# A change to a kernel

A Trainium2 kernel in Tile. Each change is traced through the code before it is run; then its result is given, and at the end why.

## The inputs

From the reference program:

~~~python
D_MODEL = 1024
BATCH = 1
SEQ = 1024
DEPTH = 2
GRID_W = 64
CTX_LEN = 256
Q_BLOCK = 128
ROPE_BASE = 10000.0
LN_EPS = 1e-5
RMS_EPS = 1e-6
DEEPNORM_ALPHA = (2.0 * DEPTH) ** 0.25
DEEPNORM_BETA = (8.0 * DEPTH) ** -0.25
DA_HEADS = 4
DA_QK = 64
DA_V = 128
DA_WIDTH = DA_HEADS * DA_V
DA_SCALE = DA_QK ** -0.5
MLA_HEADS = 8
MLA_Q_RANK = 256
MLA_KV_RANK = 128
MLA_NOPE = 64
MLA_ROPE = 32
MLA_V = 64
MLA_WIDTH = MLA_HEADS * MLA_V
MLA_SCALE = (MLA_NOPE + MLA_ROPE) ** -0.5
ML_HEADS = 4
ML_DH = 128
ML_WIDTH = ML_HEADS * ML_DH
ML_CONV = 5
ML_CHUNK = 128
NA_HEADS = 8
NA_DH = 64
NA_WIDTH = NA_HEADS * NA_DH
NA_ROWS = 8
NA_COLS = 16
NA_SCALE = NA_DH ** -0.5
EVEN_WIDTH = DA_WIDTH + MLA_WIDTH
ODD_WIDTH = ML_WIDTH + NA_WIDTH
EVEN_SPLIT = [DA_HEADS * DA_QK] * 4 + [DA_WIDTH, MLA_Q_RANK, MLA_KV_RANK, MLA_ROPE, EVEN_WIDTH]
ODD_SPLIT = [2 * ML_WIDTH, ML_WIDTH, ML_WIDTH, 4 * ML_HEADS, NA_WIDTH, NA_WIDTH, NA_WIDTH, ODD_WIDTH]
EVEN_IN = sum(EVEN_SPLIT)
def setup_inputs(seed: int = 0) -> dict:
    key = jax.random.key(seed)
    ks = iter(jax.random.split(key, 32))
    def nrm(shape, scale):
        return jax.random.normal(next(ks), shape, F32) * scale
    d = D_MODEL
    return {
        'x': nrm((BATCH, SEQ, d), 1.0),
        'c': nrm((BATCH, d), 1.0),
        'ctx': nrm((BATCH, CTX_LEN, d), 1.0),
        'c_ctx': nrm((d,), 1.0),
        'ada_w': nrm((DEPTH, d, 3 * d), d ** -0.5),
        'ada_b': nrm((DEPTH, 3 * d), 0.02),
        'ln_g': 1.0 + nrm((DEPTH, d), 0.01),
        'ln_b': nrm((DEPTH, d), 0.01),
        'ev_w_in': nrm((N_EVEN, d, EVEN_IN), d ** -0.5),
        'ev_b_in': nrm((N_EVEN, EVEN_IN), 0.01),
        'da_lambda': nrm((N_EVEN, 4, DA_QK), 0.1),
        'da_subln_g': 1.0 + nrm((N_EVEN, DA_V), 0.01),
        'mla_q_norm_g': 1.0 + nrm((N_EVEN, MLA_Q_RANK), 0.01),
        'mla_kv_norm_g': 1.0 + nrm((N_EVEN, MLA_KV_RANK), 0.01),
        'mla_w_uq': nrm((N_EVEN, MLA_Q_RANK, MLA_HEADS * (MLA_NOPE + MLA_ROPE)), MLA_Q_RANK ** -0.5),
        'mla_w_ukv': nrm((N_EVEN, MLA_KV_RANK, MLA_HEADS * (MLA_NOPE + MLA_V)), MLA_KV_RANK ** -0.5),
        'ev_w_out': nrm((N_EVEN, EVEN_WIDTH, d), EVEN_WIDTH ** -0.5 * DEEPNORM_BETA),
        'od_w_in': nrm((N_ODD, d, ODD_IN), d ** -0.5),
        'od_b_in': nrm((N_ODD, ODD_IN), 0.01),
        'ml_conv_w': nrm((N_ODD, ML_CONV, 2 * ML_WIDTH), ML_CONV ** -0.5),
        'ml_conv_b': nrm((N_ODD, 2 * ML_WIDTH), 0.01),
        'ml_f_bias': jnp.linspace(3.0, 6.0, ML_HEADS, dtype=F32) + nrm((N_ODD, 2, ML_HEADS), 0.01),
        'ml_norm_g': 1.0 + nrm((N_ODD, ML_WIDTH), 0.01),
        'na_rpb': nrm((N_ODD, NA_HEADS, 2 * NA_ROWS - 1, 2 * NA_COLS - 1), 0.02),
        'od_w_out': nrm((N_ODD, ODD_WIDTH, d), ODD_WIDTH ** -0.5 * DEEPNORM_BETA),
    }
def setup_inputs(seed=0):
    import zlib
    import numpy as np
    out = dict(_drawn_inputs(seed))
    spreads = {}
    factors = {'ada_b': 6.656,
     'ln_g': 4.048,
     'ln_b': 4.136,
     'ev_b_in': 8.0,
     'da_lambda': 7.164,
     'da_subln_g': 29.278,
     'mla_q_norm_g': 8.0,
     'mla_kv_norm_g': 8.0,
     'mla_w_uq': 4.413,
     'od_b_in': 8.0,
     'ml_conv_w': 4.746,
     'ml_conv_b': 64.0,
     'ml_f_bias': 3.529,
     'ml_norm_g': 64.0,
     'na_rpb': 47.964}
    for name, (base, spread) in spreads.items():
        noise = np.random.default_rng([zlib.crc32(name.encode()), seed]).standard_normal(out[name].shape)
        drawn = base * np.exp(spread * noise) if base else spread * noise
        out[name] = jnp.asarray(drawn.astype(out[name].dtype))
    for name, factor in factors.items():
        out[name] = (out[name] * factor).astype(out[name].dtype)
    return out
~~~

## The kernel

This version passes the check below. Parts that the changes do not touch are left out, as marked.

~~~python
import math
from contextlib import ExitStack
import numpy as np
import concourse.bass as bass
import concourse.tile as tile
from concourse import bass_utils, mybir
from concourse._compat import with_exitstack
F32 = mybir.dt.float32
FR = mybir.dt.float32r
AF = mybir.ActivationFunctionType
ALU = mybir.AluOpType
AX = mybir.AxisListType
PSUM = bass.MemoryType.PSUM
DRAM = bass.MemoryType.DRAM
P = 128
D = 1024
KT = D // P
NLAT = 1024
NCTX = 256
NT = NLAT + NCTX
TILES = NT // P
LT = NLAT // P
# ... lines 23 to 26 left out
ODD_IN = 4624
RMS_EPS = 1e-6
LN_EPS = 1e-5
ALPHA = 4.0 ** 0.25
MLA_SCALE = 96.0 ** -0.5
# ... lines 32 to 39 stand in the diff
C_SELB = 258
C_LOW = C_SELB + 256
C_UPP = C_LOW + 128
C_N = C_UPP + 128
def shape_constants():
# ... lines 45 to 65 left out
    for cq in range(16):
        for ty, (c, c0) in enumerate(((cq, 0), (16 + cq, 8), (48 + cq, 32))):
            cs = min(max(c - 8, 0), 48)
# ... lines 69 to 73 left out
def hybrid_kernel(ctx, tc, t, out, dbg=None):
    nc = tc.nc
    V, S, G, T = nc.vector, nc.scalar, nc.gpsimd, nc.tensor
    dma = nc.sync.dma_start
# ... lines 78 to 80 left out
    dram = ctx.enter_context(tc.tile_pool(name="scratch", bufs=1, space=DRAM))
    cst = const.tile([P, C_N], F32, name="cst")
    dma(out=cst, in_=t["cst"])
# ... lines 84 to 94 left out
    s_y = dram.tile([KT, P, NT], F32, name="s_y")
# ... lines 96 to 99 left out
    s_bt = dram.tile([6, P, 8, 384], F32, name="s_bt")
# ... lines 101 to 124 left out
        V.tensor_copy(out=dst, in_=ps[:, :P])
# ... lines 126 to 134 left out
        V.tensor_scalar(out=subgt, in0=vt[0][:, V0["sub"]:V0["sub"] + 1], scalar1=1.0 - (0.8 - 0.6), scalar2=None,
                        op0=ALU.mult)
        G.memset(sil, 0.0)
        S.activation(out=sil[:, :, 0], in_=vt[0][:, 0:8], func=AF.Silu)
        S.activation(out=sil[:, :, 1], in_=vt[0][:, 8:16], func=AF.Silu)
    def ada_load(l, j, pool):
        r = []
        for half in range(2):
# ... lines 143 to 148 left out
        part = pool.tile([P, 512], F32, name="part", bufs=4)
        for half, w in enumerate(ws):
# ... lines 151 to 162 left out
        V.tensor_tensor(out=mods[l][:, f0:f0 + nf, :], in0=ps[:, 0:2 * nf].rearrange("p (f c) -> p f c", c=2),
                        in1=b, op=ALU.add)
# ... lines 165 to 169 left out
        dma(out=bb, in_=t["ada_b"][l:l + 1, 2 * D:3 * D].broadcast_to([2, D]))
# ... lines 171 to 175 left out
        dma(out=s_g[l], in_=bb)
    def split(hi, lo, src):
        G.tensor_copy(out=hi, in_=src)
        G.tensor_tensor(out=lo, in0=src, in1=hi.bitcast(F32), op=ALU.subtract)
    def modulated(l, xt, t0, hi, lo, pool, psum):
        n = len(xt) * P
        c = 0 if t0 < LT else 1
        for k in range(KT):
            ps = psum.tile([P, 512], F32, name="mm")
            for i, x in enumerate(xt):
                T.transpose(ps[:, i * P:(i + 1) * P], x[:, k * P:(k + 1) * P], ident)
            h = pool.tile([P, 512], F32, name="h", bufs=1 if l == 0 else 2)
            S.activation(out=h[:, :n], in_=ps[:, :n], func=AF.Identity,
                         scale=mods[l][:, 8 + k, c:c + 1], bias=mods[l][:, k, c:c + 1])
            V.tensor_copy(out=hi[:, k, :], in_=h[:, :n])
            V.tensor_tensor(out=lo[:, k, :], in0=h[:, :n], in1=hi[:, k, :].bitcast(F32), op=ALU.subtract)
    class Banks:
        def __init__(self, pool, tag, bufs):
            self.pool, self.tag, self.bufs = pool, tag, bufs
        def tile(self, shape, dt, name):
            return self.pool.tile(shape, dt, name=self.tag, bufs=self.bufs)
    ring = [ctx.enter_context(space(name="wring", bufs=1)), None]
    turn = [0]
    def weights(src, n, scale=1.0):
        src = src if isinstance(src, list) else [src]
        pool = ring[turn[0] % 2]
# ... lines 202 to 231 stand in the diff
            self.start()
            return self.queue.pop(0)
    def product(ps, ahi, alo, bhi, blo, nk=KT):
# ... lines 235 to 240 left out
    def evac(out_, in_, share=(1, 1)):
        evac_turn[0] += 1
        if evac_turn[0] % sum(share) < share[0]:
            S.copy(out=out_, in_=in_)
        else:
            V.tensor_copy(out=out_, in_=in_)
    def parts(pool, ps, rows, n, scale=1.0):
        hi = pool.tile([P, 512], FR, name="eh", bufs=2)[0:rows, :n]
        lo = pool.tile([P, 512], FR, name="el", bufs=2)[0:rows, :n]
        S.activation(out=hi, in_=ps, func=AF.Copy, scale=scale)
        V.scalar_tensor_tensor(out=lo, in0=ps, scalar=scale, in1=hi.bitcast(F32), op0=ALU.mult, op1=ALU.subtract)
        return hi.bitcast(F32), lo.bitcast(F32)
    def keys_of(tt):
        k0 = 0 if tt < LT else LT
        return k0, NT - k0 * P
    class Task:
        def __init__(self, eng, cost, emit, after, take, give):
            self.eng, self.cost, self.emit = eng, cost, emit
            self.after, self.take, self.give = [a for a in after if a is not None], list(take), list(give)
            self.end = None
    class Plan:
        def __init__(self, **buffers):
# ... lines 263 to 270 stand in the diff
            for a in task.after:
                if a.end is None:
                    return None
                t0 = max(t0, a.end + (0.0 if a.eng_used == eng else HOP))
            for b in set(task.take):
                n = task.take.count(b)
                if len(self.buffers[b]) < n:
                    return None
                t0 = max(t0, sorted(self.buffers[b])[n - 1] + HOP)
            return t0
        def run(self, depth=160):
            left = self.tasks
            self.tasks = []
            while left:
                best = None
# ... lines 286 to 294 stand in the diff
                    self.buffers[b].remove(min(self.buffers[b]))
                task.end = t0 + cost
                task.eng_used = eng
                self.free[eng] = task.end
                for b in task.give:
                    self.buffers[b].append(task.end)
                task.emit({"V": V, "A": S, "G": G, "P": T, "D": nc.sync}[eng])
    def on_vector(n):
        return 0.07 + n / 960
    def on_scalar(n, act=True):
        return (0.15 if act else 0.06) + n / 1200
    def copy_by(eng):
        return eng.copy if eng is S else eng.tensor_copy
    class Unit:
        def operands(self, pool):
            self.pool = pool
            o = pool.tile([P, 8, NT], FR, name="o")
            return [[o[:, 2 * i + a, :] for a in range(2)] for i in range(4)]
    class Differential(Unit):
        def __init__(self, h):
            self.h = h
        def load(self, pool):
            h = self.h
            r = slice(64 * (h % 2), 64 * (h % 2) + 64)
            self.q, self.kh, self.kl, _ = self.operands(pool)
            for b in range(2):
                for i in range(2):
                    hb = slice(64 * i, 64 * i + 64)
                    dma(out=self.q[b][hb, :].bitcast(F32), in_=s_qk[b][i][h // 2, r, :])
                    dma(out=self.kh[b][hb, :].bitcast(F32), in_=s_qk[2 + b][0][h // 2, r, :])
                    dma(out=self.kl[b][hb, :].bitcast(F32), in_=s_qk[2 + b][1][h // 2, r, :])
            self.v = self.pool.tile([P, TILES, P], F32, name="v")
            dma(out=self.v, in_=s_v[:, h * P:(h + 1) * P].rearrange("(a p) n -> p a n", p=P))
            self.gate = pool.tile([P, NT], F32, name="gt")
            dma(out=self.gate, in_=s_gate[h])
        def order(self):
            return [(tt,) for tt in range(TILES)]
        def plan(self, tt):
            k0, w = keys_of(tt)
            nch = w // P
            x = {}
            def cut(b, n0, nn):
                def emit(_):
                    if n0 == 0:
                        x["s", b] = psb.tile([P, 1536], F32, name="s", bufs=2)
                    s, ql = x["s", b], self.q[b][:, tt * P:(tt + 1) * P]
                    ks = slice(k0 * P + n0, k0 * P + n0 + nn)
                    T.matmul(s[:, n0:n0 + nn], ql, self.kh[b][:, ks], start=True, stop=False)
                    T.matmul(s[:, n0:n0 + nn], ql, self.kl[b][:, ks], start=False, stop=True)
# ... lines 344 to 356 stand in the diff
                V.scalar_tensor_tensor(out=p1[:, :w], in0=p2[:, :w], scalar=ratio, in1=p1[:, :w],
                                       op0=ALU.mult, op1=ALU.add)
            def values(_):
                if tt == 0:
                    self.oo, self.sq = wide("oo", 2), wide("sq", 2)
                x["o"] = o = ptp.tile([P, 512], F32, name="tp")
                for c in range(nch):
                    T.matmul(o[:, :P], self.v[:, k0 + c, :], x["pt"][:, c, :], start=c == 0, stop=c == nch - 1)
            sl = slice(tt * P, (tt + 1) * P)
            def square(_):
                S.activation(out=self.sq[:, sl], in_=x["o"][:, :P], func=AF.Square)
            def gated(_):
                V.tensor_tensor(out=self.oo[:, sl], in0=x["o"][:, :P], in1=self.gate[:, sl], op=ALU.mult)
            ex = []
            for b in range(2):
                last = None
                for n0, nn in key_cuts(w):
# ... lines 374 to 382 stand in the diff
            self.last = plan.add("V", on_vector(P), gated, [o, sq], [], ["tp"])
            if tt == TILES - 1:
                self.finish()
        def finish(self):
            x = {}
            def sums(_):
                x["ms"] = ms = ptp.tile([P, 512], F32, name="tp")
                for tt in range(TILES):
# ... lines 391 to 396 stand in the diff
                V.tensor_scalar(out=rs, in0=rs, scalar1=RMS_EPS, scalar2=None, op0=ALU.add)
            def roots(_):
                rs = x["rs"]
                G.tensor_tensor(out=rs, in0=rs, in1=mhalf[:, 0:TILES], op=ALU.pow)
                G.tensor_tensor(out=rs, in0=rs, in1=self.r1, op=ALU.mult)
            last = plan.add("P", 2.1, sums, [self.last], ["tp"])
            last = plan.add("V", 0.5, means, [last], [], ["tp"])
            last = plan.add("G", 2.0, roots, [last])
            for t0, n in TG:
                def diag(_, t0=t0, n=n):
                    x["dg"] = dg = at.tile([P, 512], F32, name="dg", bufs=1)
                    for i in range(n):
                        G.tensor_scalar(out=dg[:, i * P:(i + 1) * P], in0=ident, scalar1=x["rs"][:, t0 + i:t0 + i + 1],
                                        scalar2=1.0, op0=ALU.mult, op1=ALU.mult)
                def spread(_, t0=t0, n=n):
                    x["ps"] = ps = ptp.tile([P, 512], F32, name="tp")
                    for i in range(n):
                        T.matmul(ps[:, i * P:(i + 1) * P], ones, x["dg"][:, i * P:(i + 1) * P], start=True, stop=True)
# ... lines 415 to 420 left out
                last = plan.add("G", 0.36 * n, diag, [last], ["dg"])
                last = plan.add("P", 0.215 * n, spread, [last], ["tp"], ["dg"])
                last = plan.add("V", on_vector(n * P), store, [last], [], ["tp"])
    class Latent(Unit):
        def __init__(self, p):
            self.p = p
        def load(self, pool):
            p = self.p
            self.qh, self.ql, self.kh, self.kl = [[o[0:96, :] for o in x] for x in self.operands(pool)]
            for a in range(2):
                for i, (q, k) in enumerate(((self.qh, self.kh), (self.ql, self.kl))):
                    dma(out=q[a].bitcast(F32), in_=s_mq[i][2 * p + a])
                    dma(out=k[a][0:64, :].bitcast(F32), in_=s_mk[i][p, 64 * a:64 * a + 64, :])
                    dma(out=k[a][64:96, :].bitcast(F32), in_=s_kr[i])
            self.v = self.pool.tile([P, TILES, P], F32, name="v")
            dma(out=self.v, in_=s_mv[:, p * P:(p + 1) * P].rearrange("(a p) n -> p a n", p=P))
            self.gate = pool.tile([P, NT], F32, name="gt")
            dma(out=self.gate, in_=s_gate[4 + p])
        def order(self):
            return [(tt, a) for tt in range(TILES) for a in range(2)]
        def plan(self, tt, a):
            k0, w = keys_of(tt)
# ... lines 443 to 449 left out
            def cut(n0, nn):
                def emit(_):
# ... lines 452 to 459 left out
            def top(_):
                x["m"] = highest(x["s"], w)
            def exps(_):
                x["p"], x["z"] = exponentials(x["s"], x["m"], w)
            def inverse(_):
                V.reciprocal(out=x["z"], in_=x["z"])
            def scale(_):
                G.tensor_scalar(out=x["p"][:, :w], in0=x["p"][:, :w], scalar1=x["z"], scalar2=1.0,
                                op0=ALU.mult, op1=ALU.mult)
            def values(_):
                x["o"] = o = ptp.tile([P, 512], F32, name="tp")
                for c in range(nch):
                    for b in range(2):
                        T.matmul(o[64 * b:64 * b + 64, :P], self.v[:, k0 + c, b * 64:(b + 1) * 64], pair[b]["pt"][:, c, :],
                                 start=c == 0, stop=c == nch - 1)
            def gated(_):
                i = tt % 2
                if i == 0:
                    self.yy = at.tile([P, 512], F32, name="yy", bufs=2)
                V.tensor_tensor(out=self.yy[:, i * P:(i + 1) * P], in0=x["o"][:, :P], in1=self.gate[:, qsl], op=ALU.mult)
                if i:
                    dma(out=s_y[4 + self.p, :, (tt - 1) * P:(tt + 1) * P], in_=self.yy[:, :2 * P])
# ... lines 482 to 489 stand in the diff
            if a:
                o = plan.add("P", 0.27 * nch, values, pair[0]["moved"] + x["moved"], ["tp"], ["pt", "pt"])
                plan.add("V", on_vector(P), gated, [o], [], ["tp"])
# ... lines 493 to 510 stand in the diff
            dma(out=raw, in_=s_y[:, :, tt * P:(tt + 1) * P].rearrange("k p n -> p k n"))
            V.tensor_copy(out=yh, in_=raw)
            G.tensor_tensor(out=yl, in0=raw, in1=yh.bitcast(F32), op=ALU.subtract)
    attn_stack = ctx.enter_context(ExitStack())
    def columns1(c0, n, scale=1.0):
        return lambda: weights(w_in1[:, c0:c0 + n], n, scale)
    w1 = Ahead([columns1(1024, 264), lambda: weights([w_in1[:, 1288:1536], w_in1[:, 2048:2064]], 264)]
               + [columns1(j * 256, 256) for j in range(4)]
               + [columns1(2064 + j * 256, 256, DA_SCALE) for j in range(2)]
               + [columns1(2576 + j * 256, 256) for j in range(2)] + [columns1(3088 + j * 256, 256) for j in range(2)]
               + [columns1(4112 + j * 256, 256) for j in range(2)] + [columns1(1536 + j * 256, 256) for j in range(2)]
               + [columns1(3600 + j * 256, 256) for j in range(2)])
    with space(name="pa", bufs=1) as pa, space(name="wa", bufs=1) as wa, \
# ... lines 524 to 526 left out
        hhi = pa.tile([P, KT, NT], FR, name="hhi")
        hlo = pa.tile([P, KT, NT], FR, name="hlo")
        rope = pa.tile([P, LT, 192], F32, name="rope")
        vec_rows0(psa)
        with space(name="xin", bufs=1, side="right") as xp, space(name="ada", bufs=1, side="right") as ap:
            part = {}
            def load_x(tg):
                r = []
                for i in range(tg[0], tg[0] + tg[1]):
                    x = xp.tile([P, D], F32, name="xt", bufs=4)
                    src = t["x"][0][i * P:(i + 1) * P, :] if i < LT else t["ctx"][0][(i - LT) * P:(i - LT + 1) * P, :]
                    dma(out=x, in_=src)
                    r.append(x)
                return r
            ws = [ada_load(0, j, ap) for j in (0, 2)]
            part[0], part[2] = [ada_part(w, xp, psa) for w in ws]
            xs = load_x(TG[0])
            ws = [ada_load(0, j, ap) for j in (1, 3)]
            part[1], part[3] = [ada_part(w, xp, psa) for w in ws]
# ... lines 546 to 551 stand in the diff
                modulated(0, xs, TG[g][0], hhi[:, :, gs], hlo[:, :, gs], xp, pst)
                if g < 2:
                    xs = load_x(TG[g + 1])
        with space(name="za", bufs=2) as za:
            def rotate(x, cs, sn, n, half, dst):
                w = 2 * half
                a = za.tile([P, 256], F32, name="ra")[:, :n * w].rearrange("p (n w) -> p n w", w=w)
                V.tensor_tensor(out=a, in0=x, in1=cs, op=ALU.mult)
                b = za.tile([P, 256], F32, name="rb")[:, :n * w].rearrange("p (n w) -> p n w", w=w)
                G.tensor_tensor(out=b[:, :, 0:half], in0=x[:, :, half:w], in1=sn[:, :, 0:half], op=ALU.mult)
                G.tensor_tensor(out=b[:, :, half:w], in0=x[:, :, 0:half], in1=sn[:, :, half:w], op=ALU.mult)
                dst = a if dst is None else dst
                V.tensor_tensor(out=dst, in0=a, in1=b, op=ALU.add)
                return dst
            def rotate_heads(x, tt, base, n, half, dst):
                w = 2 * half
# ... lines 568 to 578 left out
            def conditioning():
                ap, part = cpool, {}
                items = [(0, 4), (0, 5), (1, 0), (1, 1), (1, 2), (1, 3), (1, 4), (1, 5)]
                ws = ada_load(*items[0], ap)
                yield
                for i, (l, j) in enumerate(items):
# ... lines 585 to 591 left out
                    yield
                lrow = ap.tile([P, 4, 64], F32, name="lrow", bufs=1)
                dma(out=lrow, in_=t["da_lambda"][0:1].rearrange("o a d -> o (a d)").broadcast_to([P, 256]))
# ... lines 595 to 598 left out
                S.activation(out=lsum, in_=lsum, func=AF.Exp)
                V.tensor_tensor(out=nlam, in0=lsum[:, 1:2], in1=lsum[:, 0:1], op=ALU.subtract)
# ... lines 601 to 603 left out
                load_rows([("qk", b_in1, 0, 8), ("o", b_in1, 1536, 4), ("qn", b_in1, 2064, 4), ("kn", b_in1, 2576, 4),
                           ("g", b_in1, 3600, 8)] + [(f"w{j}", t["ml_conv_w"][0][j], 0, 8) for j in range(5)]
                          + [("cb", t["ml_conv_b"][0], 0, 8), ("ng", t["ml_norm_g"][0], 0, 4)], V1, vt[1], rows, psa)
                yield
# ... lines 608 to 614 stand in the diff
                bias = bias_of(j * 256, 256)
                for t0, n in TG:
                    tr = []
                    if j < 4:
                        tr = [pst.tile([P, 512], F32, name="tr") for _ in range(2)]
                    for tt in range(t0, t0 + n):
                        ps = psa.tile([P, 512], F32, name="mm")
                        ah, al = tok(tt)
                        product(ps[:, :256], ah, al, lambda k: hi[:, k, :256], lambda k: lo[:, k, :256])
# ... lines 624 to 641 left out
            with space(name="cp", bufs=1, side="right") as cp:
                uq = [cp.tile([P, 2, 768], FR, name=f"uq{i}") for i in range(2)]
                for a in range(3):
                    sl = slice(a * 256, (a + 1) * 256)
                    raw = staging(512).rearrange("p (k n) -> p k n", k=2)
# ... lines 647 to 649 left out
                src = t["mla_w_ukv"][0].rearrange("p (h w) -> p h w", w=P)
                for half in range(2):
# ... lines 652 to 654 left out
                    raw = staging(512).rearrange("p (h w) -> p h w", w=64)
# ... lines 656 to 675 left out
                def compressed(t0, n):
# ... lines 677 to 728 left out
                    for i in range(n):
# ... lines 730 to 747 left out
                        last = (i, z)
                    turned(*last)
                def gate(j):
                    hi, lo = next(w0)
# ... lines 752 to 768 left out
            a0 = attn_stack.enter_context(space(name="a0", bufs=1, side="right"))
            units = [Differential(h) for h in range(4)] + [Latent(p) for p in range(4)]
            units[0].load(a0)
            gate(3)
        if dbg is not None:
            dbg("A", dict(v=s_v, gate=s_gate))
    def key_cuts(w):
        return [(n0, min(512, w - n0)) for n0 in range(0, w, 512)]
    with space(name="a1", bufs=1, side="right") as a1, space(name="at", bufs=1, side="right") as at, \
            space(name="nb", bufs=1) as nb, space(name="pst", bufs=1, space=PSUM) as psb:
        ptp = Banks(psb, "tp", 2)
        def wide(name, bufs=2):
            return at.tile([P, NT], F32, name=name, bufs=bufs)
        def highest(s, w):
# ... lines 783 to 791 stand in the diff
            moved = []
            for c0 in range(0, w // P, 4):
                m = min(4, w // P - c0)
                def group(_, c0=c0, m=m):
                    if c0 == 0:
                        x["pt"] = at.tile([P, TILES, P], F32, name="pt", bufs=4)
                    x["tp", c0] = ps = ptp.tile([P, 512], F32, name="tp")
                    for c in range(m):
                        T.transpose(ps[:, c * P:(c + 1) * P], p()[:, (c0 + c) * P:(c0 + c + 1) * P], ident)
                def move(eng, c0=c0, m=m):
                    copy_by(eng)(out=x["pt"][:, c0:c0 + m, :],
                                 in_=x["tp", c0][:, :m * P].rearrange("p (c q) -> p c q", q=P))
                last = plan.add("P", 0.11 * m, group, [last], ["tp"] + (["pt"] if c0 == 0 else []),
                                ["p"] if c0 + m == w // P else [])
                moved.append(plan.add("AV", (on_scalar(m * P, False), on_vector(m * P)), move, [last], [], ["tp"]))
            return moved
        def bias_tables():
            rp = nb.tile([120, 64], F32, name="rp")
            G.memset(rp, 0.0)
            dma(out=rp[:, 16:47], in_=t["na_rpb"][0].rearrange("h r w -> (h r) w"))
            dma(out=s_rp, in_=rp)
            win = nb.tile([P, 2, 3, 32], F32, name="win")
            dma(out=win, in_=t["win"])
            neg = nb.tile([P, 384], F32, name="neg")
            G.memset(neg, NEG)
            yield
            sk = nb.tile([P, 15, 48], F32, name="sk")
            for cq in range(16):
                dma(out=sk[cq * 8:(cq + 1) * 8], in_=s_rp.rearrange("(h r) w -> h r w", h=8)[:, :, 15 - cq:63 - cq])
                if cq % 2:
                    yield
            for y in range(6):
                dma(out=s_bt[y], in_=neg.unsqueeze(1).broadcast_to([P, 8, 384]))
                yield
            tb = nb.tile([P, 3, 15, 32], F32, name="tb")
            for ty in range(3):
                V.tensor_tensor(out=tb[:, ty], in0=sk[:, :, 16 - 8 * ty:48 - 8 * ty],
                                in1=win[:, 0, ty].unsqueeze(1).broadcast_to([P, 15, 32]), op=ALU.mult)
                V.tensor_tensor(out=tb[:, ty], in0=tb[:, ty],
                                in1=win[:, 1, ty].unsqueeze(1).broadcast_to([P, 15, 32]), op=ALU.add)
            dma(out=s_tb.rearrange("c h y n -> (c h) y n"), in_=tb.rearrange("p y r w -> p y (r w)"))
            yield
            for hf in range(2):
                for ty in range(3):
                    for rq in range(8):
                        r = 8 * hf + rq
                        rs = min(max(r - 4, 0), 8)
                        k0 = rs - 4 * hf
                        r0 = rs - r + 7
                        dma(out=s_bt[3 * hf + ty, rq * 16:(rq + 1) * 16, :, k0 * 32:(k0 + 8) * 32],
                            in_=s_tb[:, :, ty, r0 * 32:(r0 + 8) * 32])
# ... lines 843 to 849 stand in the diff
        def ahead(i, n):
            def emit(_):
                if n % 2 == 0:
# ... lines 853 to 879 stand in the diff
        l = o.l
        with space(name=f"po{l}", bufs=1) as po, space(name=f"pso{l}", bufs=1, space=PSUM) as pso:
            mm, tr = Banks(pso, "mm", 4), Banks(pso, "tr", 4)
            if ln is None:
                ln = [po.tile([P, D], F32, name=k) for k in ("lg", "lb")]
                for k, x in zip(("ln_g", "ln_b"), ln):
                    dma(out=x, in_=t[k][l:l + 1, :].broadcast_to([P, D]))
            o.y.append([po.tile([P, KT, P], FR, name=f"y{x}") for x in "hl"])
            gb = [None]
            def begin(tt):
                if tt % LT == 0:
                    gb[0] = po.tile([P, D], F32, name="gb")
                    dma(out=gb[0], in_=s_g[l, tt // LT:tt // LT + 1, :].broadcast_to([P, D]))
                if tt:
                    o.load(tt)
                r = po.tile([P, D], F32, name="rr", bufs=5)
                dma(out=r, in_=residual(tt))
                return r, po.tile([P, 2, 6], F32, name="st", bufs=2), gb[0]
            def half(tt, j, r, st, gb):
                yh, yl = o.y[tt % 2]
                js = slice(j * 512, (j + 1) * 512)
                ps = mm.tile([P, 512], F32, name="mm")
                product(ps, lambda k: yh[:, k, :], lambda k: yl[:, k, :],
                        lambda k: o.parts[j][0][:, k, :], lambda k: o.parts[j][1][:, k, :])
                gp = po.tile([P, 512], F32, name="gp", bufs=2)
                V.tensor_tensor(out=gp, in0=ps, in1=gb[:, js], op=ALU.mult)
                V.scalar_tensor_tensor(out=r[:, js], in0=r[:, js], scalar=ALPHA, in1=gp, op0=ALU.mult, op1=ALU.add)
                V.bn_stats(out=st[:, j, :], in_=r[:, js])
            def end(tt, r, st, gb):
                mv = po.tile([P, 2], F32, name="mv", bufs=2)
                V.bn_aggr(out=mv, in_=st)
                rs = po.tile([P, 1], F32, name="rs", bufs=2)
                V.tensor_scalar(out=rs, in0=mv[:, 1:2], scalar1=LN_EPS, scalar2=None, op0=ALU.add)
                G.tensor_tensor(out=rs, in0=rs, in1=mhalf[:, 0:1], op=ALU.pow)
                nm = po.tile([P, 1], F32, name="nmo", bufs=2)
                V.scalar_tensor_tensor(out=nm, in0=mv[:, 0:1], scalar=-1.0, in1=rs, op0=ALU.mult, op1=ALU.mult)
                S.activation(out=r, in_=r, func=AF.Identity, scale=rs, bias=nm)
                G.tensor_tensor(out=r, in0=r, in1=ln[0], op=ALU.mult)
                V.tensor_tensor(out=r, in0=r, in1=ln[1], op=ALU.add)
                dma(out=store(tt), in_=r)
                after(tt, r, po, tr)
            first = []
# ... lines 922 to 928 stand in the diff
                    half(tt, 0, *x)
                half(tt, 1, *x)
                end(tt, *x)
    hidden_stack = ctx.enter_context(ExitStack())
    hp = hidden_stack.enter_context(space(name="hid", bufs=1))
    h1 = [[hp.tile([P, KT, 512], FR, name=f"h{i}") for i in range(2)]]
    ready = []
    def hidden(tt, r, pool, psum):
        ready.append(r)
        if len(ready) == 2 and tt < 4:
            o = slice((tt - 1) % 4 * P, (tt % 4 + 1) * P)
            hi, lo = h1[tt // 4]
            modulated(1, ready, tt - 1, hi[:, :, o], lo[:, :, o], pool, psum)
            ready.clear()
    output(out0, TILES,
# ... lines 944 to 1150 left out
    h1.append([hp.tile([P, KT, 512], FR, name=f"h{i}") for i in range(2)])
# ... lines 1152 to 1155 left out
    for key, c0, n, m in (("o", 0, 4, -1.0), ("g", 4, 4, -1.0), ("qn", 8, 4, DA_SCALE)):
        V.tensor_scalar(out=nbias[:, c0:c0 + n], in0=vt[1][:, V1[key]:V1[key] + n], scalar1=m, scalar2=None, op0=ALU.mult)
    def tok(tt):
        hi, lo = h1[tt // 4]
# ... lines 1160 to 1162 left out
        t0, n = tg
# ... lines 1164 to 1172 left out
        def bias_of(c0, n, b, at=0):
# ... lines 1174 to 1219 left out
                        V.tensor_scalar(out=acc[:, d0:d0 + n], in0=zc[:, s0 - 2:s0 - 2 + n], scalar1=col1("w0", f),
                                        scalar2=col1("cb", f), op0=ALU.mult, op1=ALU.add)
# ... lines 1222 to 1278 left out
    with space(name="nf", bufs=1, side="right") as nf, space(name="psf", bufs=1, space=PSUM) as psf:
# ... lines 1280 to 1312 left out
            def __init__(self, h):
                self.h = h
            def load(self):
                p, a = self.h // 2, self.h % 2
                r = slice(64 * a, 64 * a + 64)
                self.q = nf.tile([P, NLAT], FR, name="q", bufs=2)
                self.kh = nf.tile([P, NT], FR, name="kh", bufs=2)
                self.kl = nf.tile([P, NT], FR, name="kl", bufs=2)
                for i in range(2):
                    hb = slice(64 * i, 64 * i + 64)
                    dma(out=self.q[hb, :].bitcast(F32), in_=s_qn[i][p, r, :])
                    dma(out=self.kh[hb, :].bitcast(F32), in_=s_kn[0][p, r, :])
                    dma(out=self.kl[hb, :].bitcast(F32), in_=s_kn[1][p, r, :])
                self.bias = nf.tile([P, 6, 384], F32, name="bt", bufs=2)
                dma(out=self.bias, in_=s_bt[:, :, self.h, :].rearrange("y p n -> p y n"))
                if a == 0:
                    sh = self.shared
                    cs = slice(p * P, (p + 1) * P)
                    sh["v"] = nf.tile([P, 4, 4, P], F32, name="vn", bufs=1)
                    for g in range(4):
                        for i in range(4):
                            dma(out=sh["v"][i * 32:(i + 1) * 32, g], in_=vsrc[i][c0s[g]:c0s[g] + 32][:, :, cs])
                    sh["x"] = nf.tile([P, 2, P], F32, name="vx", bufs=1)
                    dma(out=sh["x"], in_=s_vn[NLAT:NT, cs].rearrange("(a p) n -> p a n", p=P))
                    sh["gate"] = nf.tile([P, NLAT], F32, name="ngt", bufs=1)
                    dma(out=sh["gate"], in_=s_gate[4 + p, :, 0:NLAT])
                self.v, self.x, self.gate = [self.shared[k] for k in ("v", "x", "gate")]
# ... lines 1340 to 1376 left out
                    ps = ptp.tile([P, 512], F32, name="tp")
# ... lines 1378 to 1392 left out
                o = ptp.tile([P, 512], F32, name="tp")
# ... lines 1394 to 1403 left out
        class Pipeline:
            def __init__(self):
                self.steps = []
# ... lines 1407 to 1419 left out
        units = [Neighbours(h) for h in range(8)]
        units[0].load()
        out1 = None
        for i, u in enumerate(units):
            for n, st in enumerate(u.steps()):
                if n == 1 and i + 1 < len(units):
                    units[i + 1].load()
                for _ in range(3):
                    if next(filler, 0) == 0 and out1 is None:
                        left.close()
                        hidden_stack.close()
# ... lines 1431 to 1436 stand in the diff
        if dbg is not None:
            dbg("F", dict(y1=s_y[:, :, 0:NLAT]))
    output(out1, LT, lambda tt: s_x1[tt * P:(tt + 1) * P, :], lambda tt: out[tt * P:(tt + 1) * P, :], lambda *a: None)
_NAMES = ['x', 'c', 'ctx', 'c_ctx', 'ada_w', 'ada_b', 'ln_g', 'ln_b', 'ev_w_in', 'ev_b_in', 'da_lambda', 'da_subln_g',
          'mla_q_norm_g', 'mla_kv_norm_g', 'mla_w_uq', 'mla_w_ukv', 'ev_w_out', 'od_w_in', 'od_b_in', 'ml_conv_w',
          'ml_conv_b', 'ml_f_bias', 'ml_norm_g', 'na_rpb', 'od_w_out']
def kernel(**inputs):
# ... lines 1444 to 1448 left out
    for name, a in given.items():
        arrays[f"in_{name}_dram"] = a
        aps[name] = nc.dram_tensor(f"in_{name}_dram", a.shape, mybir.dt.from_np(a.dtype), kind="ExternalInput").ap()
    out = nc.dram_tensor("out_0_dram", (NLAT, D), F32, kind="ExternalOutput").ap()
# ... lines 1453 to 1456 left out
~~~

## The check

Each version is built for the chip and then run in the instruction-level simulator with its race detector on. The run must end, and the outputs must be finite and agree with the reference within bounds. A version can fail by a data race, a semaphore race, a deadlock, NaN or inf, wrong values, a read of memory that it has not written, or a refusal by the build. The simulator fills memory that was never written with NaN and refuses most reads of bytes that still belong to an earlier tile. Tile gives a tile its slot at its first write; tiles of one tag take their slots in the order in which the code first writes them, while other ready work may be reordered; a deadlock over slots is found when the kernel is built. The race detector takes semaphore waits and drains, with what follows from them, as order. Queue order serves between TensorE's matmuls and transposes, except in the row-tile case below; on another engine it does not order a compute instruction's write after an earlier compute instruction's read, whatever the distance. It also counts as data races, when nothing orders them, two engines on one PSUM bank and 32-partition quadrant, reads included; two matmuls from different row tiles of one tiling mode into one bank and quadrant; and two Pool instructions in which different Q7 cores both read or both write the same 16 partitions, the cores being counted from each operand's start partition. A wait on an engine's compute instruction covers its earlier compute instructions. Most reads of SBUF or PSUM bytes last written under another tensor's name are refused, padding included.

## Change 1, to the kernel above

~~~diff
--- before.py
+++ after.py
@@ -32,8 +32,9 @@
 DA_SCALE = 0.125
 NEG = -1.0e30
 HOP = 0.2
+RANK = 0
 ENG = mybir.EngineType
-MANUAL = {ENG.PE, ENG.DVE, ENG.Activation, ENG.Pool}
+MANUAL = {ENG.PE}
 C_ID = 0
 C_ONE = 128
 C_SEL = 256
@@ -202,30 +203,60 @@
         turn[0] += 1
         hi = pool.tile([P, KT, WC], FR, name="whi")[:, :, :n]
         lo = pool.tile([P, KT, WC], FR, name="wlo")[:, :, :n]
+        pieces = []
         for k0 in (0, 4):
-            raw = staging(4 * n).rearrange("p (k n) -> p k n", n=n)
-            n0 = 0
-            for part in src:
-                m = part.shape[1]
-                dma(out=raw[:, :, n0:n0 + m], in_=part[k0 * P:(k0 + 4) * P].rearrange("(k p) n -> p k n", p=P))
-                n0 += m
-            halves(hi[:, k0:k0 + 4], lo[:, k0:k0 + 4], raw, scale)
-        return hi, lo
+            def loads(raw, k0=k0):
+                raw = raw.rearrange("p (k n) -> p k n", n=n)
+                n0 = 0
+                for part in src:
+                    m = part.shape[1]
+                    dma(out=raw[:, :, n0:n0 + m], in_=part[k0 * P:(k0 + 4) * P].rearrange("(k p) n -> p k n", p=P))
+                    n0 += m
+                return raw
+            pieces.append(Piece(4 * n, loads, hi[:, k0:k0 + 4], lo[:, k0:k0 + 4], scale))
+        return (hi, lo), pieces
     def staging(n):
         return ring[0].tile([P, 4 * WC], F32, name="raw")[:, :n]
-    def halves(hi, lo, raw, scale=1.0, eng=G):
-        if scale != 1.0:
-            S.activation(out=hi, in_=raw, func=AF.Copy, scale=scale)
-            V.scalar_tensor_tensor(out=lo, in0=raw, scalar=scale, in1=hi.bitcast(F32), op0=ALU.mult, op1=ALU.subtract)
-            return
+    class Piece:
+        def __init__(self, n, loads, hi, lo, scale=1.0, eng=G):
+            self.n, self.loads, self.hi, self.lo, self.scale, self.eng = n, loads, hi, lo, scale, eng
+        def load(self, _=None):
+            self.raw = self.loads(staging(self.n))
+        def high(self, _=None):
+            if self.scale != 1.0:
+                S.activation(out=self.hi, in_=self.raw, func=AF.Copy, scale=self.scale)
+            else:
+                S.copy(out=self.hi, in_=self.raw)
+        def low(self, _=None):
+            hi = self.hi.bitcast(F32)
+            if self.scale != 1.0:
+                V.scalar_tensor_tensor(out=self.lo, in0=self.raw, scalar=self.scale, in1=hi, op0=ALU.mult,
+                                       op1=ALU.subtract)
+            else:
+                self.eng.tensor_tensor(out=self.lo, in0=self.raw, in1=hi, op=ALU.subtract)
+    def at_once(pieces):
+        for piece in pieces:
+            piece.load()
+            piece.high()
+            piece.low()
+    def spread(plan, pieces, after):
+        for piece in pieces:
+            last = plan.add("D", 4.0, piece.load, after, ["raw"])
+            last = plan.add("A", on_scalar(piece.n, False), piece.high, [last])
+            plan.add("V" if piece.eng is V else "G", piece.n / 450, piece.low, [last], [], ["raw"])
+    def halves(hi, lo, raw):
         S.copy(out=hi, in_=raw)
-        eng.tensor_tensor(out=lo, in0=raw, in1=hi.bitcast(F32), op=ALU.subtract)
+        G.tensor_tensor(out=lo, in0=raw, in1=hi.bitcast(F32), op=ALU.subtract)
     class Ahead:
         def __init__(self, items):
             self.items, self.queue = list(items), []
+        def begin(self):
+            w, pieces = self.items.pop(0)()
+            self.queue.append(w)
+            return pieces
         def start(self):
             if self.items:
-                self.queue.append(self.items.pop(0)())
+                at_once(self.begin())
         def __next__(self):
             if not self.queue:
                 self.start()
@@ -263,8 +294,9 @@
             self.tasks = []
             self.free = dict.fromkeys("PVAGD", 0.0)
             self.buffers = {k: [0.0] * n for k, n in buffers.items()}
-        def add(self, eng, cost, emit, after=(), take=(), give=()):
+        def add(self, eng, cost, emit, after=(), take=(), give=(), rank=1):
             self.tasks.append(Task(eng, cost, emit, after, take, give))
+            self.tasks[-1].rank = rank
             return self.tasks[-1]
         def start(self, task, eng):
             t0 = self.free[eng]
@@ -286,9 +318,9 @@
                 for n, task in enumerate(left[:depth]):
                     for eng in task.eng:
                         t0 = self.start(task, eng)
-                        if t0 is not None and (best is None or t0 < best[0] - 1e-6):
-                            best = (t0, n, eng)
-                t0, n, eng = best
+                        if t0 is not None and (best is None or (round(t0, 4), task.rank, n) < best[:3]):
+                            best = (round(t0, 4), task.rank, n, eng)
+                t0, _, n, eng = best
                 task = left.pop(n)
                 cost = task.cost[task.eng.index(eng)] if isinstance(task.cost, tuple) else task.cost
                 for b in task.take:
@@ -344,13 +376,12 @@
                 return emit
             def exps(b):
                 def emit(_):
-                    x["p", b], x["z", b] = exponentials(x["s", b], x["m", b], w)
+                    if tt == 0 and b == 0:
+                        self.r1 = at.tile([P, TILES], F32, name="r1", bufs=2)
+                    x["p", b], x["z", b] = exponentials(x["s", b], x["m", b], w, None if b else self.r1[:, tt:tt + 1])
                 return emit
             def scale(_):
                 p1, z1, p2, z2 = x["p", 0], x["z", 0], x["p", 1], x["z", 1]
-                if tt == 0:
-                    self.r1 = at.tile([P, TILES], F32, name="r1", bufs=2)
-                V.reciprocal(out=self.r1[:, tt:tt + 1], in_=z1)
                 ratio = at.tile([P, 1], F32, name="ratio", bufs=4)
                 V.reciprocal(out=ratio, in_=z2)
                 V.scalar_tensor_tensor(out=ratio, in0=ratio, scalar=z1, in1=nlam, op0=ALU.mult, op1=ALU.mult)
@@ -374,9 +405,9 @@
                     last = plan.add("P", 2 * nn / 2400, cut(b, n0, nn), [last], ["s"] if n0 == 0 else [])
                 def top(_, b=b):
                     x["m", b] = highest(x["s", b], w)
-                last = plan.add("V", on_vector(w), top, [last])
-                ex.append(plan.add("A", on_scalar(w) + 0.1, exps(b), [last], ["p"], ["s"]))
-            last = plan.add("V", 0.5 + on_vector(w), scale, ex, [], ["p"])
+                last = plan.add("V", on_vector(w), top, [last], rank=RANK)
+                ex.append(plan.add("A", on_scalar(w) + 0.1, exps(b), [last], ["p"], ["s"], rank=RANK))
+            last = plan.add("V", 0.35 + on_vector(w), scale, ex, [], ["p"])
             moved = turned(lambda: x["p", 0], x, w, last)
             o = plan.add("P", 0.215 * nch, values, moved, ["tp"], ["pt"])
             sq = plan.add("A", on_scalar(P), square, [o])
@@ -391,6 +422,7 @@
                     T.matmul(ms[:, tt:tt + 1], self.sq[:, tt * P:(tt + 1) * P], ones[:, 0:1], start=True, stop=True)
             def means(_):
                 x["rs"] = rs = at.tile([P, TILES], F32, name="rs", bufs=2)
+                V.reciprocal(out=self.r1, in_=self.r1)
                 V.scalar_tensor_tensor(out=rs, in0=x["ms"][:, :TILES], scalar=1.0 / P, in1=self.r1,
                                        op0=ALU.mult, op1=ALU.mult)
                 V.tensor_tensor(out=rs, in0=rs, in1=self.r1, op=ALU.mult)
@@ -482,8 +514,8 @@
             last = None
             for n0, nn in key_cuts(w):
                 last = plan.add("P", 3 * nn / 2400, cut(n0, nn), [last], ["s"] if n0 == 0 else [])
-            last = plan.add("V", on_vector(w), top, [last])
-            last = plan.add("A", on_scalar(w) + 0.1, exps, [last], ["p"], ["s"])
+            last = plan.add("V", on_vector(w), top, [last], rank=RANK)
+            last = plan.add("A", on_scalar(w) + 0.1, exps, [last], ["p"], ["s"], rank=RANK)
             last = plan.add("V", 0.08, inverse, [last])
             last = plan.add("G", 0.1 + w / 1050, scale, [last])
             x["moved"] = turned(lambda: x["p"], x, w, last)
@@ -493,18 +525,23 @@
     class Output:
         def __init__(self, l, w_out, tile0):
             self.l, self.w_out, self.parts = l, w_out, []
-            self.weights(0, [tile0[:, i * 4096:(i + 1) * 4096].rearrange("p (k n) -> p k n", k=KT) for i in range(2)])
             self.y = [[tile0[:, i * 1024:(i + 1) * 1024].rearrange("p (k n) -> p k n", k=KT) for i in (8, 9)]]
+            self.first = self.weights(0, [tile0[:, i * 4096:(i + 1) * 4096].rearrange("p (k n) -> p k n", k=KT)
+                                          for i in range(2)])
         def weights(self, half, pair):
             wh, wl = pair
+            pieces = []
             for j in range(2):
                 js = slice(j * 256, (j + 1) * 256)
                 cs = slice(half * 512 + j * 256, half * 512 + (j + 1) * 256)
                 for k0 in (0, 4):
-                    raw = staging(1024).rearrange("p (k n) -> p k n", k=4)
-                    dma(out=raw, in_=self.w_out[k0 * P:(k0 + 4) * P, cs].rearrange("(k p) n -> p k n", p=P))
-                    halves(wh[:, k0:k0 + 4, js], wl[:, k0:k0 + 4, js], raw, eng=V if half else G)
+                    def loads(raw, k0=k0, cs=cs):
+                        raw = raw.rearrange("p (k n) -> p k n", k=4)
+                        dma(out=raw, in_=self.w_out[k0 * P:(k0 + 4) * P, cs].rearrange("(k p) n -> p k n", p=P))
+                        return raw
+                    pieces.append(Piece(1024, loads, wh[:, k0:k0 + 4, js], wl[:, k0:k0 + 4, js], eng=V if half else G))
             self.parts.append((wh, wl))
+            return pieces
         def load(self, tt):
             yh, yl = self.y[tt % 2]
             raw = staging(1024).rearrange("p (k n) -> p k n", k=KT)
@@ -546,6 +583,7 @@
             ada_feature(0, part, 0, 8, psa)
             ada_feature(0, part, 8, 8, psa)
             w_first = weights(w_in0[:, 0:256], 256)
+            at_once(w_first[1])
             dma(out=rope, in_=t["rope"].rearrange("(a p) n -> p a n", p=P))
             for g in range(3):
                 gs = slice(TG[g][0] * P, (TG[g][0] + TG[g][1]) * P)
@@ -608,7 +646,7 @@
             cond_pieces = conditioning()
             def columns(c0, n):
                 return lambda: weights(w_in0[:, c0:c0 + n], n)
-            w0 = Ahead([lambda: w_first] + [columns(j * 256, 256) for j in range(1, 6)]
+            w0 = Ahead([lambda: (w_first[0], [])] + [columns(j * 256, 256) for j in range(1, 6)]
                        + [columns(1536 + a * 208, 208) for a in range(2)] + [columns(1952 + j * 256, 256) for j in range(4)])
             for j in range(6):
                 hi, lo = next(w0)
@@ -783,9 +821,10 @@
             nm = at.tile([P, 1], F32, name="nm", bufs=4)
             V.tensor_reduce(out=nm, in_=s[:, :w], axis=AX.X, op=ALU.max, negate=True)
             return nm
-        def exponentials(s, nm, w):
+        def exponentials(s, nm, w, z=None):
             p = wide("p", 4)
-            z = at.tile([P, 1], F32, name="zs", bufs=6)
+            if z is None:
+                z = at.tile([P, 1], F32, name="zs", bufs=6)
             S.activation(out=p[:, :w], in_=s[:, :w], func=AF.Exp, bias=nm, accum_out=z)
             return p, z
         def turned(p, x, w, last):
@@ -843,7 +882,7 @@
                         if rq % 2:
                             yield
         tables = bias_tables()
-        plan = Plan(s=2, p=4, pt=4, tp=2, dg=1)
+        plan = Plan(s=2, p=4, pt=4, tp=2, dg=1, raw=1)
         manual = attn_stack.enter_context(ExitStack())
         manual.enter_context(tc.manual_schedule(engines=MANUAL))
         state = {}
@@ -853,27 +892,30 @@
                     next(tables, None)
                 if n == 1 and i + 1 < len(units):
                     units[i + 1].load((a1, a0)[i % 2])
-                if i + 1 == len(units):
-                    if n == 1:
-                        state["out"] = Output(0, t["ev_w_out"][0],
-                                              a0.tile([P, 8, NT], FR, name="o").rearrange("p a n -> p (a n)"))
+            return emit
+        for i, u in enumerate(units):
+            if i + 1 == len(units):
+                done = plan.tasks[-1]
+            order = u.order()
+            for n, step in enumerate(order):
+                first = len(plan.tasks)
+                u.plan(*step)
+                if i + 1 == len(units) and n == 2:
+                    def final(_):
                         state["ln"] = [a0.tile([P, D], F32, name=k) for k in ("v", "gt")]
                         for k, x_ in zip(("ln_g", "ln_b"), state["ln"]):
                             dma(out=x_, in_=t[k][0:1, :].broadcast_to([P, D]))
-                    if n == 8:
-                        state["out"].load(0)
-                        w1.start()
-            return emit
-        for i, u in enumerate(units):
-            for n in range(len(u.order())):
-                first = len(plan.tasks)
-                u.plan(*u.order()[n])
+                    out0 = Output(0, t["ev_w_out"][0], a0.tile([P, 8, NT], FR, name="o").rearrange("p a n -> p (a n)"))
+                    spread(plan, out0.first, [done])
+                    plan.add("D", 1.0, final, [done])
+                    spread(plan, w1.begin(), [done])
+                    plan.add("D", 4.0, lambda _: out0.load(0), [done])
                 plan.tasks[first].emit = (lambda f, g: lambda e: (f(e), g(e)))(plan.tasks[first].emit, ahead(i, n))
         plan.run()
         manual.close()
         for _ in tables:
             pass
-        out0, ln0 = state["out"], state["ln"]
+        ln0 = state["ln"]
         if dbg is not None:
             dbg("B", dict(y=s_y))
     def output(o, ntiles, residual, store, after, ln=None):
@@ -922,7 +964,7 @@
             for tt in range(2):
                 first.append(begin(tt))
                 half(tt, 0, *first[tt])
-            o.weights(1, [po.tile([P, KT, 512], FR, name=f"w{x}") for x in "hl"])
+            at_once(o.weights(1, [po.tile([P, KT, 512], FR, name=f"w{x}") for x in "hl"]))
             for tt in range(ntiles):
                 x = first[tt] if tt < 2 else begin(tt)
                 if tt >= 2:
@@ -1431,6 +1473,7 @@
                         pw = ctx.enter_context(space(name="pw", bufs=1))
                         out1 = Output(1, t["od_w_out"][0],
                                       pw.tile([P, 8, NT], FR, name="o").rearrange("p a n -> p (a n)"))
+                        at_once(out1.first)
                 line.push(u, st)
         line.drain()
         out1.load(0)
~~~

### Trace

1. The hunks in order.
- `MANUAL = {ENG.PE}`: only TensorE stays hand-scheduled; `RANK = 0` added.
- `weights`: allocates `whi`/`wlo` and returns `Piece`s; staging load and split are deferred. New `at_once`, `spread`, `Ahead.begin`; plan buffer `raw`, tag "raw" in `ring[0]` (bufs=1).
- `Plan.add` and `run`: a rank tie-break in the emit order.
- Differential `exps`/`scale`: `accum_out` for b=0 writes `self.r1[:, tt]`; the per-tile reciprocal is gone.
- `means`: one `V.reciprocal` over all of `r1`.
- Latent: ranks only.
- `Output`: weights become pieces in `self.first`.
- `at_once(w_first[1])`; `(w_first[0], [])` in `w0`.
- `exponentials` takes an optional `z`.
- `Plan(..., raw=1)`.
- Last unit: `out0` is made at plan-build time, and the pieces, `final`, `w1.begin()` and `out0.load(0)` become tasks after `done`.
- `at_once` at the second output half and for `out1.first`.

2. Direct callers of `weights`. `Ahead.start` runs `at_once(self.begin())`, and each piece does `load`, `high`, `low`, which is the earlier order with the earlier engines. `w_first` is filled by `at_once(w_first[1])`, and its lambda returns an empty piece list. `halves(hi, lo, raw)` loses `scale` and `eng`. Its other callers lie in left-out lines. The printed paths are equivalent.

3. The arithmetic of `r1`. `exps(0)` writes z1 into `r1[:, tt]`, an fp32 SBUF column of shape [128,1], for tt = 0..9 (TILES = 1280/128 = 10). `scale` reads it as `scalar=z1`, which is the same value as before. `means` inverts all 10 columns once. It is emitted after `sums`, which follows `gated` of tt=9.
- Could a `scale` of an earlier tile be emitted after the inversion? The `sums` matmuls read `self.sq` of every tile, so the passing code already needs those tiles emitted first.
- Here `top` and `exps` get rank 0, but ties are still broken by index n, and the `s`/`p` buffers keep tiles in a short window.
- `r1` is created at tt=0, b=0, the first `exps` of the unit, before any use.

The values are unchanged.

4. Slots of `r1` (bufs=2). Unit h+2 first writes it on ScalarE, which needs unit h's `roots` finished. That is ten steps earlier and does not depend on unit h+2, so no cycle forms here.

5. When `out0`'s tile is made. The build loop finishes before `plan.run()`, so `a0.tile([P, 8, NT], FR, name="o")` is called before any emit. Pool use: unit 0 takes a0, and unit i+1 takes `(a1, a0)[i % 2]`, so a0 holds units 0, 2, 4, 6. The `tile()` order for tag "o" is therefore unit 0, out0, unit 2, 4, 6. The slot is given at the first write. out0's first write is `piece.high`, emitted after `done`. `done = plan.tasks[-1]` is the `gated` task of unit 6's last step (tt=9, a=1), and unit 6's loads were emitted at unit 5, n=1. The write order is 0, 2, 4, 6, out0. Unit 6's score matmuls all precede `done` in the plan, and so in the TensorE order. The release does not wait on out0. The same holds for "v" and "gt" in `final`, whose last unit-6 readers are `values` and `gated`. The early `whi` call from `w1.begin()` likewise takes its slot only when written.

6. The plan buffer `raw`. `spread` adds, per piece, D load (cost 4.0, takes `raw`), A `high`, and G `low` (gives `raw`). There are 4 out0 pieces (j = 0,1 by k0 = 0,4) and 2 w1 pieces. Piece k+1's load cannot start until piece k's `low` has been planned. Among these six pieces the one "raw" slot is therefore used as load, high, low, load, and so on.

7. Does `out0.load(0)` respect that buffer? The task is `plan.add("D", 4.0, lambda _: out0.load(0), [done])`, with no `take`. Its body is `raw = staging(1024)`, a DMA from `s_y`, `V.tensor_copy(out=yh, ...)` and `G.tensor_tensor(out=yl, ...)`.
- Let E = `done.end + HOP`. Piece 0's load runs E to E+4.
- `final` has the lower index and runs E+4 to E+5.
- Piece 0's `high` starts no earlier than E+4.2 and costs 0.06 + 1024/1200 = 0.91. Its `low` starts no earlier than E+5.31.
- At E+5 the other loads return `None` because `raw` is empty, so `out0.load(0)` is chosen at E+5.

The emit order is: DMA into raw A, probably `high` of A, then the DMA into raw B with its two readers, then `low` of A. Raw B needs the one slot, so it waits for `low` of A on GpSimd, while B's GpSimd subtract is written before that `low`. With Pool no longer in `MANUAL`, Tile may reorder ready work, so `low` of A can run first. A is still first written before B. No slot deadlock follows from the printed lines.

8. What that load reads. `s_y[:, :, tt*P:(tt+1)*P]` with tt=0 covers all eight k, including k = 7.
- `s_y[4 + self.p, ...]` for unit 7 has p = 3, so it is `s_y[7]`. Columns 0..255 are written in `gated` only when `i` = 1, that is at tt=1, a=1, step n=3.
- In the passing code the load was at n == 8, after that store. Now its only predecessor is `done`, from unit 6.

9. Is that store emitted before E+5? Per latent step with w = 1280:
- TensorE: scores 3·1280/2400 = 1.6, transposes 0.11·10 = 1.1, and values 2.7 per pair, about 4.05 per step. Four steps cost about 16.
- `values` of unit 7, tt=0 and tt=1 each take two `pt` (four in all) and cost 2.7 each on P.
- Suppose the plan runs unit 7 as far ahead as the buffers allow. All four of its first steps hold four `pt` only after unit 6's tt=9 `values` gives back two. Unit 6's tiles 8 and 9 are short (w = 256), and they finish about one pipeline latency after their scores.
- At `done`, unit 7 has had roughly that latency of TensorE time, a few units. The chain of step n=3 is scores, top 1.4, exp 1.3, scale 1.3, transposes, values 2.7, and it starts after three earlier steps' scores. It ends more than ten units after unit 7 begins.

The load at E+5 precedes the store in program order by a clear margin. Tile then records the read first and the store as a later write, which is ordered and so not a race. The read takes `s_y[7, :, 0:128]` before anything has written it.

10. Consequence. `s_y` is a DRAM tile with no earlier writer printed for k = 7. Lines 96 to 99 and 101 to 124 are left out. The DMA copies never-written bytes, which the simulator fills with NaN, into `raw`. They pass to `yh`/`yl` at k = 7. `half(0, ...)` contracts over all k, so every row of token tile 0 becomes NaN. It flows through the layer norm into `s_x1` and `h1`, and then to layer 1. The bytes never belonged to an earlier tile, so the refusal for stale ownership does not apply on the printed lines.

11. Remaining places. The second-half `at_once` keeps `eng=V`. `at_once(out1.first)` fills out1 right where it is made, and `out1.load(0)` stays after `line.drain()`. Dropping DVE, ACT and Pool from `MANUAL` hands their order to Tile, which still places the semaphores.

12. Weighing. The build-time risks, the early `tile()` of tag "o" and the unguarded "raw" slot, close on first-write allocation and on reorderable GpSimd work. The fault that holds on every schedule is the load of `s_y[7]` emitted before unit 7 stores it. The forecast is NaN met in tile 0's output stage. A refusal of the unwritten read is the next most likely form.

Verdict before the run: it produces NaN or inf (chance of passing: 10 in 100).

### Result

The version produced NaN or inf.

~~~text
NonfiniteError: s_y_79 has 16384 nan elements, 12.5%
~~~

## Trying a fix

Step 9 found it. 16384 is 128·128, one eighth of the 8·128·128 elements that `out0.load(0)` reads from `s_y`: the k = 7 slice. Its task waits only for `done`; it has to wait for unit 7's `gated` at n = 3, and take the `raw` slot that step 7 found missing.

~~~diff
--- before.py
+++ after.py
@@ -910,5 +910,6 @@
                     plan.add("D", 1.0, final, [done])
                     spread(plan, w1.begin(), [done])
-                    plan.add("D", 4.0, lambda _: out0.load(0), [done])
+                if i + 1 == len(units) and n == 3:
+                    plan.add("D", 4.0, lambda _: out0.load(0), [plan.tasks[-1]], ["raw"], ["raw"])
                 plan.tasks[first].emit = (lambda f, g: lambda e: (f(e), g(e)))(plan.tasks[first].emit, ahead(i, n))
         plan.run()
~~~

After `u.plan` at n = 3, which is tt = 1 and a = 1, `plan.tasks[-1]` is the `gated` task that stores `s_y[7]` columns 0 to 255, so the load is emitted behind that store and Tile orders the two. Taking and giving `raw` in one task keeps the staging uses one after another, and each `low` gives the buffer back, so the plan cannot stall. What remains is a later fault hidden by the NaN, such as in the `r1` order or the unpinned engines. Chance of passing: 82 in 100.

The patched version passed the check.

The run confirms that the plan and the build finish and the NaN is gone; the patched version was not run on a chip. The new edge cures the fault. The patch gives up planning the load during a piece's use of `raw`. The `raw` part was not tested alone, and the failing version got through the build without it. Slabs 0 to 6 have no edge to the load and still rest on the plan's order.

## Why change 1 failed

Tile derives dependencies from program order, which here is the order in which the plan emits its tasks: a read emitted first waits for no later write. A planned read of a DRAM tile therefore has to be emitted after every task that stores bytes it reads; an `after` edge to such a task makes that certain for the bytes that this task stores. Before the change, `if n == 8` in `ahead` delayed the load past that store.

A chip would be harmed too: one eighth of token tile 0's contraction would use stale DRAM bytes.

The trace in hindsight. Step 8 decided it, with step 9's timing estimate. One detail of step 9 is false: `values` "each take two `pt`". They take `tp` and give back two `pt`; `group` in `turned` takes each `pt`.

Steps 10 and 12 follow the NaN into `s_x1`, `h1` and "tile 0's output stage". The message names `s_y_79`, so the run likely stopped at the load, and that flow was not run.

The result settles two doubts: the build accepted the early "o" tile and the unguarded "raw" use (steps 5, 7), and the unwritten read showed as NaN, not as a refusal. The patched version guards "raw" all the same. Steps 2 and 10 rested on left-out lines; step 9's run-ahead was a guess.

To carry over. When a prefetch from a DRAM scratch tile moves from a fixed step into a planned task, list the bytes it reads in every slab and check that its `after` list, or something else that fixes the emit order, places it behind every task that stores any of them. Tile orders a read only after writes emitted before it.
